# A change to a kernel

A Trainium2 kernel in Tile. Each change is traced through the code before it is run; then its result is given, and at the end why.

## The inputs

From the reference program:

~~~python
D_MODEL = 2048
BATCH = 1
SEQ = 256
DEPTH = 1
HEAD_DIM = 128
BRANCH_WIDTH = D_MODEL // 2
N_BRANCH = 3
PLE_DIM = 256
NORM_EPS = 1e-6
LRU_BLOCK = 64
LRU_BLOCKS = BRANCH_WIDTH // LRU_BLOCK
CONV_WIDTH = 4
LRU_C = 8.0
NSA_HEADS = BRANCH_WIDTH // HEAD_DIM
NSA_KV_HEADS = 2
NSA_GROUP = NSA_HEADS // NSA_KV_HEADS
NSA_KV_WIDTH = NSA_KV_HEADS * HEAD_DIM
CMP_BLOCK = 32
CMP_STRIDE = 16
CMP_HIDDEN = 256
SEL_BLOCK = 64
SEL_TOPK = 16
WINDOW = 512
NSA_Q_BLOCK = 32
FOX_HEADS = BRANCH_WIDTH // HEAD_DIM
FOX_Q_BLOCK = 128
FORGET_BIAS = 3.0
N_IN = sum(size for _, size in IN_SPLITS)
kernel_name = 'hybrid_rglru_nsa_fox_block'
~~~

The reference program's inputs, by name, type and shape:

~~~text
x: float32 [1, 256, 2048]
p: float32 [1, 1, 256, 256]
ln_gain: float32 [1, 2048]
w_in: float32 [1, 2048, 15904]
b_in: float32 [1, 15904]
conv_w: float32 [1, 4, 1024]
conv_b: float32 [1, 1024]
lru_wa: float32 [1, 16, 64, 64]
lru_ba: float32 [1, 1024]
lru_wx: float32 [1, 16, 64, 64]
lru_bx: float32 [1, 1024]
lru_lambda: float32 [1, 1024]
cmp_w1: float32 [1, 2, 4096, 256]
cmp_w2: float32 [1, 2, 256, 128]
cmp_pos: float32 [1, 2, 32, 128]
nsa_q_gain: float32 [1, 128]
nsa_k_gain: float32 [1, 128]
fox_q_gain: float32 [1, 128]
fox_k_gain: float32 [1, 128]
w_branch: float32 [1, 3, 1024, 2048]
w_out: float32 [1, 2048, 2048]
w_ple: float32 [1, 256, 2048]
ple_gain: float32 [1, 2048]
w_ple_gate: float32 [1, 2048, 2048]
~~~

## The kernel

This version passes the check below. Parts that the changes do not touch are left out, as marked.

~~~python
from collections import deque
from contextlib import ExitStack
import numpy as np
import concourse.bass as bass
import concourse.tile as tile
from concourse import mybir
from concourse._compat import with_exitstack
F32 = mybir.dt.float32
R32 = mybir.dt.float32r
AF = mybir.ActivationFunctionType
OP = mybir.AluOpType
AX = mybir.AxisListType
P = 128
D = 2048
S = 256
# ... lines 16 to 25 left out
KT = D // P
KW = 528
OFF = {}
# ... lines 29 to 37 left out
for _name, _n in (("ln_gain", 16), ("conv_w", 32), ("conv_b", 8), ("ba", 8), ("bx", 8), ("lam", 8),
                  ("nq", 1), ("nk", 1), ("fq", 1), ("fk", 1), ("pos", 64), ("lru_x", 8), ("cmp", 4),
                  ("lru_gate", 8), ("nsa_gate", 8), ("fox_gate", 8), ("merge", 48), ("ple", 16)):
# ... lines 41 to 50 left out
ROWS = [
    ("kk", 0, [("k_slc", 0, 256), ("k_win", 0, 256)]),
    ("vs", 0, [("v_slc", 0, 256), ("bgate", 0, 16)]),
    ("vs", 1, [("v_win", 0, 256), ("bgate", 16, 8), ("fox_f", 0, 8)]),
# ... lines 55 to 60 stand in the diff
    def item(kind, key, ks, n, src, rows=2, needs=(), starts=(), **more):
        return [dict(kind=kind, key=key, k=i, nk=rows, n=n, src=src, first=i == 0, last=i + rows == ks,
                     starts=starts if i == 0 else (),
                     needs=needs(i) if callable(needs) else needs if i == 0 else (), **more)
                for i in range(0, ks, rows)]
# ... lines 66 to 94 stand in the diff
        out += item("proj", c, 8, 512, ("w_branch", b, [(512 * j, 512)]),
                    needs=lambda k, b=b: (f"ysplit{b}{k // 2}",))
        if c == 3:
            out += cols("fox_gate", 0) + cols("fox_gate", 1)
    for j in range(4):
        out += item("out", j, KT, 512, ("w_out", None, [(512 * j, 512)]), needs=lambda k: (f"mt{k // 4}",))
    for c0, n in ((0, 512), (512, 512), (1024, 512), (1536, 256), (1792, 128), (1920, 128)):
        out += item("gate", (c0, n), KT, n, ("w_ple_gate", None, [(c0, n)]), rows=1024 // n,
                    needs=lambda k: (f"ht{k // 4}",))
    at = 0
# ... lines 105 to 108 left out
class Side:
    def __init__(self, banks, most):
        self.pending = deque()
        self.active = []
        self.urgent = []
# ... lines 114 to 119 stand in the diff
    def urge(self, name, gen):
# ... lines 121 to 128 stand in the diff
            for task in list(group):
                try:
                    moved |= bool(next(task[1]))
                except StopIteration:
                    self.done.add(task[0])
                    group.remove(task)
                    moved = True
        return moved or bool(self.pending and len(self.active) < self.most)
    def bank(self):
        while not self.free:
            yield False
        return self.free.pop(0)
    def pair(self):
        while True:
            for b in (0, 2):
                if b in self.free and b + 1 in self.free:
                    self.free.remove(b)
                    self.free.remove(b + 1)
# ... lines 147 to 153 stand in the diff
@with_exitstack
def block_kernel(ctx: ExitStack, tc: tile.TileContext, io):
    nc = tc.nc
    V, A, T, G = nc.vector, nc.scalar, nc.tensor, nc.gpsimd
    pool = lambda name, bufs=1, **k: ctx.enter_context(tc.tile_pool(name=name, bufs=bufs, **k))
    cp = pool("cp")
    wp = pool("wp")
    k8 = pool("k8", 11)
    k4 = pool("k4", 4)
    k2 = pool("k2", 9)
    k1 = pool("k1", 10)
    sp = pool("sp", 12)
    pp = pool("pp", 1, space=bass.MemoryType.PSUM)
    dp = pool("dp", 1, space=bass.MemoryType.DRAM)
    ctx.enter_context(tc.manual_schedule())
    uid = [0]
    def nm(s):
        uid[0] += 1
        return f"{s}_{uid[0]}"
    def big(shape, dt=F32, name="b8"):
        return k8.tile(shape, dt, tag="k8", name=nm("k8_" + name))
    def mid(shape, dt=F32, name="b4"):
        return k4.tile(shape, dt, tag="k4", name=nm("k4_" + name))
    def two(shape, dt=F32, name="b2"):
        return k2.tile(shape, dt, tag="k2", name=nm("k2_" + name))
    def one(shape, dt=F32, name="b1"):
        return k1.tile(shape, dt, tag="k1", name=nm("k1_" + name))
    def sml(shape, dt=F32, name="s"):
        return sp.tile(shape, dt, tag="sp", name=nm("sp_" + name))
# ... lines 183 to 185 left out
    pairs = [pp.tile([P, 2, 512], F32, name=f"pair{i}") for i in range(2)]
    def bk(b):
        return pairs[b // 2][:, b % 2, :]
    def bk2(b):
        return pairs[b // 2]
    side = Side(range(4), 2)
    def split(hi, lo, src, scale=None):
        if scale is None:
            A.activation(hi, src, AF.Copy)
            V.tensor_tensor(lo, src, f(hi), op=OP.subtract)
        else:
            A.activation(hi, src, AF.Copy, scale=scale)
            V.scalar_tensor_tensor(lo, src, scale, f(hi), op0=OP.mult, op1=OP.subtract)
    def mm3(out, lh, ll, rh, rl, start, stop):
        T.matmul(out, lh, rh, start=start, stop=False)
        T.matmul(out, lh, rl, start=False, stop=False)
        T.matmul(out, ll, rh, start=False, stop=stop)
    halves, total = plan()
    cuts = [h for h in halves if h["kind"] != "cmp"]
    for i, h in enumerate(halves):
        h["at"] = i
    for i, h in enumerate(cuts):
        h["nth"] = i
    wsrc = io["w"]
    assert total == wsrc.shape[0]
    def issue(h):
        m = h["nk"] * h["n"]
        raw = wp.tile([P, 1024], F32, tag="raw", bufs=RAW, name=nm("raw"))
        h["raw"] = raw
        nc.sync.dma_start(raw[:, :m], bass.AP(tensor=wsrc.tensor, offset=wsrc.offset + h["off"],
                                              ap=[[m, P], [1, m]]))
    def cut(h):
        m = h["nk"] * h["n"]
        wh = wp.tile([P, 1024], R32, tag="wh", bufs=3, name=nm("wh"))
        wl = wp.tile([P, 1024], R32, tag="wl", bufs=3, name=nm("wl"))
        split(wh[:, :m], wl[:, :m], h["raw"][:, :m])
        h["wh"] = wh[:, :m].rearrange("p (k n) -> p k n", n=h["n"])
        h["wl"] = wl[:, :m].rearrange("p (k n) -> p k n", n=h["n"])
    turn = [0]
    def by_rows(h, x):
# ... lines 226 to 229 left out
        for k in range(h["nk"]):
            hi, lo = x(h["k"] + k)
# ... lines 232 to 236 left out
    def by_cols(h, x):
        if h["first"]:
            turn[0] ^= 1
        nct = h["n"] // P
        out = [mains[2 * turn[0] + c // 2][:, (c % 2) * S:(c % 2 + 1) * S] for c in range(nct)]
        for k in range(h["nk"]):
            hi, lo = x(h["k"] + k)
            a, z = h["first"] and k == 0, h["last"] and k == h["nk"] - 1
            for c in range(nct):
                cs = slice(c * P, (c + 1) * P)
                mm3(out[c], h["wh"][:, k, cs], h["wl"][:, k, cs], hi, lo, a and c % 2 == 0, z and c % 2 == min(1, nct - 1))
        return out
    def banks_of(h):
        nct = h["n"] // P
        return [(mains[2 * turn[0] + q][:, :min(2, nct - 2 * q) * S], 2 * q, min(2, nct - 2 * q))
                for q in range((nct + 1) // 2)]
    def halves_of(pairs_):
        return lambda k: (pairs_[k // 8][0][:, k % 8, :], pairs_[k // 8][1][:, k % 8, :])
    st = {}
    pT = two([P, 2, S], name="pT")
    xT = [big([P, 8, S], name="xT") for _ in range(2)]
# ... lines 258 to 274 stand in the diff
    tri = mask2[:, 1, :]
    cmask = cst[:, CST["cmask"]:CST["cmask"] + 32].rearrange("p (t c) -> p t c", t=2)
    def vcol(name, i=0):
        return vec[:, VEC[name] + i:VEC[name] + i + 1]
    e_dram = dp.tile([P, KT, S], F32, name="e_dram")
    c_dram = dp.tile([8, S], F32, name="c_dram")
    half_n = cp.tile([P, 8], F32, name="half_n")
    ones = cp.tile([P, P], F32, name="ones")
    V.memset(half_n, -0.5)
    V.memset(ones, 1.0)
    def rsqrt(out, ss, n):
        V.tensor_scalar(out, ss, 1.0 / n, EPS, op0=OP.mult, op1=OP.add)
        rows, m = out.shape[0], out.shape[1]
        G.tensor_tensor(out, out, half_n[:rows, :m], op=OP.pow)
    def softplus(out, x, n):
        a, b, c, d = (sml([P, n], name="spl") for _ in range(4))
        V.scalar_tensor_tensor(a, x, -1.0, x, op0=OP.mult, op1=OP.max)
        A.activation(a, a, AF.Exp, scale=-1.0)
        V.tensor_scalar(b, a, 2.0, None, op0=OP.add)
        V.reciprocal(b, b)
        V.tensor_tensor(a, a, b, op=OP.mult)
        V.tensor_tensor(b, a, a, op=OP.mult)
        V.tensor_scalar(c, b, 1.0 / 17, None, op0=OP.mult)
        for m in (15, 13, 11, 9, 7, 5, 3):
            V.scalar_tensor_tensor(c, c, 1.0 / m, b, op0=OP.add, op1=OP.mult)
# ... lines 300 to 318 stand in the diff
        rsqrt(r, bk(b)[:, :4], D)
# ... lines 320 to 326 stand in the diff
        V.tensor_copy(out, bk(b)[:, S:])
        side.back(b)
        st[name] = out
    hn = [(big([P, 8, S], R32, name="hnh"), big([P, 8, S], R32, name="hnl")) for _ in range(2)]
# ... lines 331 to 333 left out
    gqf = cp.tile([P, 1], F32, name="gqf")
    bg = cp.tile([P, NT, 24], F32, name="bg")
    ff = cp.tile([P, NT, 8], F32, name="ff")
# ... lines 337 to 354 stand in the diff
        nl = sml([P, 8], name="nl")
        V.tensor_scalar(nl, vec[:, VEC["lam"]:VEC["lam"] + 8], -1.0, None, op0=OP.mult)
        softplus(spc, nl, 8)
        V.tensor_scalar(spn, spc, -8.0, None, op0=OP.mult)
        V.tensor_scalar(spc, spc, 8.0, None, op0=OP.mult)
        V.tensor_scalar(gqn, vcol("nq"), SCALE, None, op0=OP.mult)
        V.tensor_scalar(gqf, vcol("fq"), SCALE, None, op0=OP.mult)
        yield True
    def ple_chunk(h):
        j = h["key"]
        if j == 0:
            st["e"] = [big([P, 8, S], name="e") for _ in range(2)]
        for ap, c, m in banks_of(h):
            k = 4 * (j % 2) + c
# ... lines 369 to 375 stand in the diff
            if k % 2:
                yield True
        for i in range(2):
            G.dma_start(e_dram[:, 8 * i:8 * i + 8, :], e[i])
        yield True
    def silu_cols(dst, k0, out, name):
# ... lines 382 to 393 stand in the diff
        wd = mid([P, 2, 2, P], name="wd")
        G.dma_start(wd, io["wd"][:, 2 * i:2 * i + 2])
        for c in range(2):
            ct = 2 * i + c
            V.tensor_scalar(uc[:, c, :], u[:, ct, :], vcol("conv_w", 4 * ct + 3), vcol("conv_b", ct),
                            op0=OP.mult, op1=OP.add)
            for s in (1, 2, 3):
                V.scalar_tensor_tensor(uc[:, c, s:], u[:, ct, :S - s], vcol("conv_w", 4 * ct + 3 - s),
                                       uc[:, c, s:], op0=OP.mult, op1=OP.add)
            yield True
        split(uch, ucl, uc)
        yield True
# ... lines 406 to 413 stand in the diff
                    uch[:, c, :], ucl[:, c, :], True, True)
        yield True
        rec, inp, th = (two([P, 2, S], name="lru") for _ in range(3))
        for c in range(2):
            ct = 2 * i + c
            A.activation(rec[:, c, :], bk(b + c)[:, :S], AF.Sigmoid, bias=vcol("ba", ct))
            A.activation(inp[:, c, :], bk(b + c)[:, S:], AF.Sigmoid, bias=vcol("bx", ct))
        side.back(b, b + 1)
        yield True
        for c in range(2):
            ct = 2 * i + c
            A.activation(th[:, c, :], rec[:, c, :], AF.Tanh, scale=spc[:, ct:ct + 1])
        for c in range(2):
            ct = 2 * i + c
            A.activation(rec[:, c, :], rec[:, c, :], AF.Exp, scale=spn[:, ct:ct + 1])
        V.tensor_tensor(inp, inp, uc, op=OP.mult)
        yield True
        A.activation(uc, rec, AF.Square)
        V.scalar_tensor_tensor(th, uc, 1.0, th, op0=OP.add, op1=OP.mult)
        yield True
        A.activation(th, th, AF.Sqrt)
        V.tensor_tensor(th, th, inp, op=OP.mult)
        yield True
        for c in range(2):
# ... lines 438 to 444 stand in the diff
            src = z[:, 2 * kv:2 * kv + 2, :]
            win = bass.AP(tensor=src.tensor, offset=src.offset,
                          ap=[list(src.ap[0]), [1, NR], [S, 2], [16, NCMP]])
            pos = vec[:, VEC["pos"] + NR * kv:VEC["pos"] + NR * (kv + 1)]
            V.tensor_tensor(x.rearrange("p r (g i) -> p r g i", g=2), win,
                            pos[:, :, None, None].to_broadcast([P, NR, 2, NCMP]), op=OP.add)
            st["xs"].append(x)
            yield True
    def cmp_end():
        b = st["cmpb"]
        hp = bk(b)[:, :4 * 32].rearrange("p (q i) -> p q i", q=4)[:, :, :30]
        hid, sg = (one([P, 4, 30], name="hid") for _ in range(2))
# ... lines 457 to 463 stand in the diff
            for q in range(2):
                T.matmul(bk(b)[:NCMP, 256 + g * P:256 + (g + 1) * P], hid[:, 2 + q, g * NCMP:(g + 1) * NCMP],
                         w2[:, 1, q, :], start=q == 0, stop=q == 1)
        yield True
        split(vch, vcl, bk(b)[:NCMP, 256:512].rearrange("p (g d) -> p g d", g=2))
        ss, kc = sml([P, 1], name="kcs"), one([P, P], name="kc")
        A.activation(kc[:30, :], bk(b)[:30, 128:256], AF.Square, accum_out=ss[:30, :])
# ... lines 471 to 477 stand in the diff
        yield from side.wait("kk")
        split(st["kh"][:, :, 256:271], st["kl"][:, :, 256:271], src, vcol("nk"))
        side.back(b)
        yield True
    def norm_rows(z, n, dst):
        m = n // P
        ss = sml([P, NT, m], name="nss")
        for t in range(NT):
            junk = two([P, m, P], name="junk")
            A.activation(junk.rearrange("p h d -> p (h d)"), z[t], AF.Square)
            V.tensor_reduce(ss[:, t, :], junk, axis=AX.X, op=OP.add)
# ... lines 489 to 492 left out
        for t in range(NT):
            V.tensor_tensor(dst(t), z[t].rearrange("p (h d) -> p h d", h=m),
                            ss[:, t, :, None].to_broadcast([P, m, P]), op=OP.mult)
        yield True
    def kk_task(z):
        zn = [two([P, 4, P], name="zn") for _ in range(NT)]
# ... lines 499 to 504 stand in the diff
            yield True
            for g in range(2):
                src = bk(b)[:, g * S:(g + 1) * S].rearrange("p (t k) -> p t k", t=2)
                def to(x):
                    return bass.AP(tensor=x.tensor, offset=x.offset + g * KW + sw * P,
                                   ap=[list(x.ap[0]), [272, 2], [1, P]])
                split(to(st["kh"]), to(st["kl"]), src, vcol("nk"))
            side.back(b)
            yield True
    def nsa_task(g, pr, t):
        yield from side.wait(f"q{g}", "kks", "cmpend", "vec")
# ... lines 516 to 521 stand in the diff
        yield True
# ... lines 523 to 529 stand in the diff
                mm3(bk(b + 1)[:, :256], qh[:, a, :], ql[:, a, :], kh[:, g, 272:KW], kl[:, g, 272:KW], True, True)
        def views(p):
            return [bass.AP(tensor=p.tensor, offset=p.offset + w * P, ap=[list(p.ap[0]), [272, t + 1], [1, P]])
                    for w in range(2)]
        def soft(b, p, m, s):
            V.tensor_tensor_reduce(p[:, 256:272], bk(b)[:, 256:272], cmask[:, t, :], -1.0, FLOOR,
                                   OP.add, OP.min, m[:, 0:1])
            for w, pv in enumerate(views(p)):
# ... lines 538 to 543 left out
            A.activation(p[:, 256:272], p[:, 256:272], AF.Exp, bias=m[:, 0:1], scale=-1.0, accum_out=s[:, 0:1])
            for w, pv in enumerate(views(p)):
                A.activation(pv, pv, AF.Exp, bias=m[:, 1 + w:2 + w], scale=-1.0, accum_out=s[:, 1 + w:2 + w])
        def weigh(p, s, h):
# ... lines 548 to 551 left out
            for w, pv in enumerate(views(p)):
                V.tensor_scalar(pv, pv, s[:, 1 + w:2 + w], None, op0=OP.mult)
        ps = []
        for a in range(2):
            b = yield from (side.pair() if t else side.bank())
            scores(b, a)
            yield True
            p = k2.tile([P, KW], F32, tag="prob", bufs=PROB, name=nm("prob"))
            m, s = sml([P, 3], name="m"), sml([P, 3], name="sm")
            soft(b, p, m, s)
            side.back(*([b, b + 1] if t else [b]))
# ... lines 563 to 569 stand in the diff
            for i, c in enumerate((0, 128, 272, 400)[:nb]):
                T.transpose(bk(b)[:, i * P:(i + 1) * P], ps[a][:, c:c + P], ident)
# ... lines 572 to 584 stand in the diff
            rh = pth[:, i].rearrange("p a q -> p (a q)")
            rl = ptl[:, i].rearrange("p a q -> p (a q)")
            mm3(out, vh[:, sw, blk, g, :], vl[:, sw, blk, g, :], rh, rl, i == 0, False)
# ... lines 588 to 594 stand in the diff
        yield True
    def forget_task():
        yield from side.wait("vec")
# ... lines 598 to 604 stand in the diff
        yield True
# ... lines 606 to 612 stand in the diff
        V.tensor_scalar(cq.rearrange("p t h -> p (t h)"), bk(b)[:, :16], -1.0, None, op0=OP.mult)
        side.back(b)
        yield True
    def fox_task(h):
# ... lines 617 to 622 stand in the diff
        for i, x in enumerate((fq, fk)):
            for t in range(NT):
                T.transpose(bk(b)[:, i * S + t * P:i * S + (t + 1) * P], x[:, h, t, :], ident)
        yield True
        qh, ql, kh, kl = (one([P, S], R32, name="fx") for _ in range(4))
# ... lines 628 to 634 stand in the diff
        bias = two([P, 3 * P], name="fbias")
        V.scalar_tensor_tensor(bias[:, :P], nck[:, :P], cq[:, 0, h:h + 1], tri, op0=OP.add, op1=OP.add)
        V.scalar_tensor_tensor(bias[:, P:], nck, cq[:, 1, h:h + 1],
                               mask2.rearrange("p b k -> p (b k)"), op0=OP.add, op1=OP.add)
        yield True
        p = two([P, 3 * P], name="fprob")
        m, s = sml([P, 2], name="fm"), sml([P, 2], name="fs")
        cols = (slice(0, P), slice(P, 3 * P))
        for t in range(NT):
            V.tensor_tensor_reduce(p[:, cols[t]], bk(b)[:, cols[t]], bias[:, cols[t]], -1.0, FLOOR,
                                   OP.add, OP.min, m[:, t:t + 1])
            A.activation(p[:, cols[t]], p[:, cols[t]], AF.Exp, bias=m[:, t:t + 1], scale=-1.0, accum_out=s[:, t:t + 1])
# ... lines 647 to 650 left out
        for t in range(NT):
# ... lines 652 to 658 stand in the diff
        yield True
# ... lines 660 to 666 stand in the diff
        yield True
        A.activation(fq[:, h].rearrange("p t d -> p (t d)"), bk(b)[:, :S], AF.Copy)
        side.back(b)
# ... lines 670 to 675 stand in the diff
            if gate is not None:
                V.tensor_tensor(s, s, gate[:, i:i + 2, :], op=OP.mult)
            split(yh[:, i:i + 2, :], yl[:, i:i + 2, :], s)
            side.done.add(f"{name}{i // 2}")
            yield True
    def start(name):
        if name == "ysplit0":
            st["ys"] = (big([P, 8, S], R32, name="yh"), big([P, 8, S], R32, name="yl"))
            side.urge(name, y_split(name, st["yl"], [f"lru{q}" for q in range(4)]))
            for hh in range(8):
                side.add(f"fox{hh}", fox_task(hh))
        elif name == "ysplit1":
# ... lines 688 to 694 stand in the diff
            split(hi[:, k:k + 2, :], lo[:, k:k + 2, :], src[j // 2][:, k:k + 2, :], scale)
            yield True
    def rows_chunk(h, out):
        what, c, n, bias = h["what"], h["key"], h["n"], st["bias"]
        if what == "fox_v":
            if c == 0:
                st["fv"] = big([P, 8, NT, P], name="fv")
            for t in range(NT):
                V.tensor_tensor(st["fv"][:, 4 * c:4 * c + 4, t, :], out[t].rearrange("p (h d) -> p h d", h=4),
                                bias.rearrange("p (h d) -> p h d", h=4), op=OP.add)
            side.done.add(f"fv{c}")
            return
        z = [two([P, 512], name="z") for _ in range(NT)]
        for t in range(NT):
            V.tensor_tensor(z[t][:, :n], out[t], bias[:, :n], op=OP.add)
        if what == "kk":
# ... lines 711 to 716 left out
        elif what == "vs":
# ... lines 718 to 720 left out
            for t in range(NT):
                split(st["vh"][:, c, t], st["vl"][:, c, t], z[t][:, :256].rearrange("p (g d) -> p g d", g=2))
                b = bg[:, t, 16 * c:16 + 8 * c]
                A.activation(b, z[t][:, 256:272 - 8 * c], AF.Tanh, scale=0.5)
# ... lines 725 to 729 left out
        elif what == "nsa_q":
            if c == 0:
                st["qn"] = big([P, 8, NT, P], name="qn")
# ... lines 733 to 736 left out
        else:
            key = "fq" if what == "fox_q" else "fk"
            if c == 0:
                st[key] = big([P, 8, NT, P], name=key)
            side.add(f"{key}{c}", norm_rows(z, 512, lambda t: st[key][:, 4 * c:4 * c + 4, t, :]))
# ... lines 742 to 773 stand in the diff
    def proj_chunk(h):
        b, j = divmod(h["key"], 4)
        if b == 0 and j == 0:
            st["merged"] = [big([P, 8, S], name="merged") for _ in range(2)]
        for ap, c, _ in banks_of(h):
# ... lines 779 to 786 left out
        if b == 2:
            if j == 0:
                st["mt"] = [(big([P, 8, S], R32, name="mth"), big([P, 8, S], R32, name="mtl")) for _ in range(2)]
            side.urge(f"mt{j}", split_cols(f"mt{j}", st["mt"], st["merged"], j, 0.5))
    def out_chunk(h):
        j = h["key"]
        if j == 0:
            st["h"] = [big([P, 8, S], name="h") for _ in range(2)]
            st["ht"] = [(big([P, 8, S], R32, name="hth"), big([P, 8, S], R32, name="htl")) for _ in range(2)]
        for ap, c, m in banks_of(h):
# ... lines 797 to 799 left out
        side.urge(f"ht{j}", split_cols(f"ht{j}", st["ht"], st["h"], j))
    def gate_chunk(h):
        c0, n = h["key"]
        for ap, c, m in banks_of(h):
            k = c0 // P + c
            s = two([P, 2 * S], name="fin")[:, :m * S]
            A.activation(s, ap, AF.Tanh, scale=0.5)
            V.scalar_tensor_tensor(s, s, 1.0, st["ec"][:, c:c + m, :].rearrange("p a s -> p (a s)"),
                                   op0=OP.add, op1=OP.mult)
            V.tensor_tensor(s, s, st["h"][k // 8][:, k % 8:k % 8 + m, :].rearrange("p a s -> p (a s)"), op=OP.add)
            nc.sync.dma_start(io["out"][:, k:k + m, :], s.rearrange("p (a s) -> p a s", s=S))
    def before(h):
        if h["kind"] == "rows":
            st["bias"] = b = wp.tile([P, 512], F32, tag="bias", bufs=2, name=nm("bias"))
            src = io["b_in"]
            G.dma_start(b[:, :h["n"]], bass.AP(tensor=src.tensor, offset=src.offset + h["boff"],
                                               ap=[[0, P], [1, h["n"]]]))
        elif h["kind"] == "out":
            st["xc"] = mid([P, 4, S], name="xc")
            G.dma_start(st["xc"], io["xT"][:, 4 * h["key"]:4 * h["key"] + 4])
        elif h["kind"] == "gate":
            c0, n = h["key"]
            st["ec"] = mid([P, n // P, S], name="ec")
            G.dma_start(st["ec"], e_dram[:, c0 // P:(c0 + n) // P, :])
    def need(h):
        for name in h["needs"]:
            n = 0
            while name not in side.done:
                n += 1
                assert n < 2000, name
# ... lines 830 to 857 stand in the diff
        elif kind == "rows":
            out = by_rows(h, halves_of(hn))
        elif kind == "proj":
            by_cols(h, lambda k: (st["ys"][0][:, k, :], st["ys"][1][:, k, :]))
        elif kind == "out":
            by_cols(h, halves_of(st["mt"]))
        elif kind == "gate":
            by_cols(h, halves_of(st["ht"]))
        else:
            kv = h["key"]
            if h["first"] and kv == 0:
                while not side.free:
                    side.tick()
                st["cmpb"] = side.free.pop()
            raw = h["raw"].rearrange("p (k n) -> p k n", n=HID)
            for k in range(h["nk"]):
                for q in range(2):
                    T.matmul(bk(st["cmpb"])[:, (2 * kv + q) * 32:(2 * kv + q) * 32 + 30],
                             raw[:, k, q * P:(q + 1) * P], st["xs"][kv][:, h["k"] + k, :],
                             start=h["first"] and k == 0 and kv == 0 and q == 0,
                             stop=h["last"] and k == h["nk"] - 1 and kv == 1 and q == 1)
            if h["last"] and kv == 1:
                side.add("cmpend", cmp_end())
# ... lines 881 to 886 stand in the diff
                rows_chunk(h, out)
            elif kind == "proj":
                proj_chunk(h)
            elif kind == "out":
# ... lines 891 to 896 stand in the diff
    while side.tick():
        pass
    assert not side.active and not side.urgent
STALLS = []
RAW, LOADS, PROB = 6, 5, 4
def stream(arrays):
    parts = []
    for h in plan()[0]:
        name, i, seg = h["src"]
        w = arrays[name] if i is None else arrays[name][i]
        rows = slice(h["k"] * P, (h["k"] + h["nk"]) * P)
        w = np.concatenate([w[rows, a:a + m] for a, m in seg], axis=1)
        parts.append(w.reshape(h["nk"], P, h["n"]).transpose(1, 0, 2).ravel())
    return np.concatenate(parts)
# ... lines 911 to 920 left out
def kernel(x, p, ln_gain, w_in, b_in, conv_w, conv_b, lru_wa, lru_ba, lru_wx, lru_bx, lru_lambda,
# ... lines 922 to 927 left out
    bias = lambda nm, n: col(a(b_in)[OFF[nm]:OFF[nm] + n])
# ... lines 929 to 933 left out
    vec = np.concatenate([
# ... lines 935 to 941 left out
    ], axis=1)
# ... lines 943 to 956 left out
    io = {k[3:]: nc.dram_tensor(k, v.shape, F32, kind="ExternalInput").ap() for k, v in arrays.items()}
    io["out"] = nc.dram_tensor("out_0", (P, KT, S), F32, kind="ExternalOutput").ap()
# ... lines 959 to 962 left out
~~~

## The check

Each version is built for the chip and then run in the instruction-level simulator with its race detector on. The run must end, and the outputs must be finite and agree with the reference within bounds. A version can fail by a data race, a semaphore race, a deadlock, NaN or inf, wrong values, a read of memory that it has not written, or a refusal by the build. The simulator fills memory that was never written with NaN and refuses most reads of bytes that still belong to an earlier tile. Tile gives a tile its slot at its first write; tiles of one tag take their slots in the order in which the code first writes them, while other ready work may be reordered; a deadlock over slots is found when the kernel is built.

## Change 1, to the kernel above

~~~diff
--- before.py
+++ after.py
@@ -55,6 +55,10 @@
     ("nsa_q", 0, [("nsa_q", 0, 512)]),
     ("nsa_q", 1, [("nsa_q", 512, 512)]),
 ] + [(nm, c, [(nm, 512 * c, 512)]) for c in range(2) for nm in ("fox_q", "fox_k", "fox_v")]
+LAG = 2
+def lag():
+    for _ in range(LAG):
+        yield True
 def segments(cols):
     return [(OFF[nm] + a, n) for nm, a, n in cols]
 def plan():
@@ -66,29 +70,25 @@
     def cols(what, c, starts=(), parts=None):
         parts = parts or [(what, 512 * c, 512)]
         return item("cols", c, KT, 512, ("w_in", None, segments(parts)), what=what, starts=starts)
-    out = []
+    def rows(first, last):
+        for r in range(first, last):
+            what, c, parts = ROWS[r]
+            yield item("rows", c, KT, sum(m for _, _, m in parts), ("w_in", None, segments(parts)), what=what,
+                       boff=sum(m for _, _, ps in ROWS[:r] for _, _, m in ps))
+    out = cols("cmp", 0, parts=[("k_cmp", 0, 256), ("v_cmp", 0, 256)]) + cols("lru_x", 0) + cols("lru_x", 1)
+    base = cols("lru_gate", 0) + cols("lru_gate", 1)
+    for r in rows(0, 3):
+        base += r
     for j in range(4):
-        out += item("ple", j, 2, 512, ("w_ple", None, [(512 * j, 512)]))
-    out += cols("cmp", 0, parts=[("k_cmp", 0, 256), ("v_cmp", 0, 256)])
-    lru = [h for what in ("lru_x", "lru_gate") for c in range(2) for h in cols(what, c)]
+        base += item("ple", j, 2, 512, ("w_ple", None, [(512 * j, 512)]))
     cmp = [h for kv in range(2) for h in item("cmp", kv, NR, HID, ("cmp_w1", kv, [(0, HID)]), rows=4,
                                               needs=("cmpx",))]
-    out += lru[:4]
-    lru = lru[4:]
-    while lru:
-        out += lru[:2] if len(lru) <= 2 * len(cmp) else lru[:1]
-        lru = lru[2:] if len(lru) <= 2 * len(cmp) else lru[1:]
-        out += cmp[:1]
-        cmp = cmp[1:]
-    out += cmp
-    boff = 0
-    for what, c, parts in ROWS:
-        seg = segments(parts)
-        n = sum(m for _, m in seg)
-        out += item("rows", c, KT, n, ("w_in", None, seg), what=what, boff=boff)
-        boff += n
-        if what == "nsa_q":
-            out += cols("nsa_gate", c)
+    for i in range(0, len(base), 2):
+        out += base[i:i + 2] + cmp[i // 2:i // 2 + 1]
+    for c, r in enumerate(rows(3, 5)):
+        out += r + cols("nsa_gate", c)
+    for r in rows(5, len(ROWS)):
+        out += r
     for c in range(12):
         b, j = divmod(c, 4)
         out += cols("merge", c, starts=(f"ysplit{b}",) if j == 0 else ())
@@ -114,6 +114,7 @@
         self.most = most
         self.free = list(banks)
         self.used = []
+        self.now = 0
         self.done = set()
     def add(self, name, gen):
         self.pending.append((name, gen))
@@ -121,8 +122,9 @@
         self.urgent.append((name, gen))
     def tick(self):
         moved = bool(self.used)
-        self.free = sorted(self.free + self.used)
-        self.used = []
+        self.now += 1
+        self.free = sorted(self.free + [b for t, b in self.used if t <= self.now])
+        self.used = [(t, b) for t, b in self.used if t > self.now]
         while len(self.active) < self.most and self.pending:
             self.active.append(self.pending.popleft())
         for group in (self.urgent, self.active):
@@ -147,7 +149,7 @@
                     return b
             yield False
     def back(self, *banks):
-        self.used += banks
+        self.used += [(self.now + LAG, b) for b in banks]
     def wait(self, *names):
         while not all(n in self.done for n in names):
             yield False
@@ -258,17 +260,14 @@
     cst = cp.tile([P, N_CST], F32, name="cst")
     vec = cp.tile([P, N_VEC], F32, name="vec")
     w2 = cp.tile([P, 2, 2, P], F32, name="w2")
-    nc.sync.dma_start(pT, io["pT"])
+    def x_pair(i):
+        return xT[i // 4][:, 2 * (i % 4):2 * (i % 4) + 2, :]
     A.dma_start(vec, io["vec"])
+    for i in range(LOADS):
+        nc.sync.dma_start(x_pair(i), io["xT"][:, 2 * i:2 * i + 2])
+        issue(halves[i])
     A.dma_start(cst, io["cst"])
-    issue(halves[0])
-    nc.sync.dma_start(xT[0][:, :4, :], io["xT"][:, :4])
-    nc.sync.dma_start(xT[0][:, 4:, :], io["xT"][:, 4:8])
-    issue(halves[1])
-    nc.sync.dma_start(xT[1][:, :4, :], io["xT"][:, 8:12])
-    nc.sync.dma_start(xT[1][:, 4:, :], io["xT"][:, 12:])
-    for i in range(2, LOADS):
-        issue(halves[i])
+    G.dma_start(pT, io["pT"])
     G.dma_start(w2, io["w2"])
     ident = cst[:, CST["ident"]:CST["ident"] + 128]
     mask2 = cst[:, CST["mask"]:CST["mask"] + 256].rearrange("p (b k) -> p b k", b=2)
@@ -300,19 +299,19 @@
         V.scalar_tensor_tensor(c, c, 1.0, a, op0=OP.add, op1=OP.mult)
         V.tensor_scalar(d, x, 0.0, None, op0=OP.max)
         V.scalar_tensor_tensor(out, c, 2.0, d, op0=OP.mult, op1=OP.add)
-    def row_scales(name, tiles):
-        parts = []
-        for x in tiles:
-            sq = big([P, 8, S], name="sq")
-            q = one([P, S], name="sqs")
+    def squares(x, acc, first):
+        if first:
+            A.activation(acc, x, AF.Square)
+        else:
+            sq = two([P, 2, S], name="sq")
             A.activation(sq, x, AF.Square)
-            V.tensor_reduce(q, sq.rearrange("p k s -> p s k"), axis=AX.X, op=OP.add)
-            parts.append(q)
-            yield True
+            V.tensor_tensor(acc, acc, sq, op=OP.add)
+    def row_scales(name, acc):
         b = yield from side.bank()
+        yield from lag()
         for t in range(NT):
-            for i, q in enumerate(parts):
-                T.matmul(bk(b)[:, 2 * t:2 * t + 2], q[:, t * P:(t + 1) * P], ones[:, :2],
+            for i in range(2):
+                T.matmul(bk(b)[:, 2 * t:2 * t + 2], acc[:, i, t * P:(t + 1) * P], ones[:, :2],
                          start=i == 0, stop=i == 1)
         yield True
         r = sml([P, 4], name="rsc")
@@ -320,7 +319,7 @@
         dg = one([P, S], name="dg")
         for t in range(NT):
             V.tensor_scalar(dg[:, t * P:(t + 1) * P], ident, r[:, 2 * t:2 * t + 1], None, op0=OP.mult)
-        yield True
+        yield from lag()
         T.matmul(bk(b)[:, S:], ones, dg, start=True, stop=True)
         yield True
         out = one([P, S], name="rs")
@@ -337,18 +336,17 @@
     cq = cp.tile([P, NT, 8], F32, name="cq")
     vch, vcl = (cp.tile([NCMP, 2, P], R32, name=n) for n in ("vch", "vcl"))
     pTh, pTl = two([P, 2, S], R32, name="pTh"), two([P, 2, S], R32, name="pTl")
-    def hn_task():
-        yield from row_scales("rs", xT)
-        for k in range(KT):
-            x = xT[k // 8][:, k % 8, :]
-            A.activation(x, x, AF.Copy, scale=vcol("ln_gain", k))
-        yield True
-        for k in range(0, KT, 2):
-            ks = slice(k % 8, k % 8 + 2)
-            x = xT[k // 8][:, ks, :]
-            V.tensor_tensor(x, x, st["rs"][:, None, :].to_broadcast([P, 2, S]), op=OP.mult)
-            split(hn[k // 8][0][:, ks, :], hn[k // 8][1][:, ks, :], x)
-            yield True
+    xacc = two([P, 2, S], name="xacc")
+    def hn_first(i):
+        hi, lo = (t[:, 2 * (i % 4):2 * (i % 4) + 2, :] for t in hn[i // 4])
+        for k in range(2):
+            split(hi[:, k, :], lo[:, k, :], x_pair(i)[:, k, :], vcol("ln_gain", 2 * i + k))
+    def hn_again(i):
+        hi, lo = (t[:, 2 * (i % 4):2 * (i % 4) + 2, :] for t in hn[i // 4])
+        x = x_pair(i)
+        for k in range(2):
+            V.scalar_tensor_tensor(x[:, k, :], x[:, k, :], vcol("ln_gain", 2 * i + k), st["rs"], op0=OP.mult, op1=OP.mult)
+        split(hi, lo, x)
     def vec_task():
         a = VEC["lru_gate"]
         V.tensor_scalar(vec[:, a:], vec[:, a:], 0.5, None, op0=OP.mult)
@@ -369,7 +367,11 @@
             A.activation(st["e"][j // 2][:, k:k + m, :].rearrange("p a s -> p (a s)"), ap, AF.Copy)
     def ple_task():
         e = st["e"]
-        yield from row_scales("ers", e)
+        acc = two([P, 2, S], name="eacc")
+        for k in range(0, KT, 2):
+            squares(e[k // 8][:, k % 8:k % 8 + 2, :], acc, k == 0)
+            yield True
+        yield from row_scales("ers", acc)
         for k in range(KT):
             x = e[k // 8][:, k % 8, :]
             V.scalar_tensor_tensor(x, x, vcol("ple", k), st["ers"], op0=OP.mult, op1=OP.mult)
@@ -382,12 +384,15 @@
         for c, ps in enumerate(out):
             hb = vcol(name, k0 + c)
             t = one([P, S], name="th")
+            x = dst[:, k0 + c, :]
             A.activation(t, ps, AF.Tanh, bias=hb, scale=0.5)
-            x = dst[:, k0 + c, :]
-            V.tensor_scalar(x, ps, 0.5, hb, op0=OP.mult, op1=OP.add)
+            A.activation(x, ps, AF.Identity, bias=hb, scale=0.5)
             V.scalar_tensor_tensor(x, t, 1.0, x, op0=OP.add, op1=OP.mult)
+            if c % 2:
+                yield True
     def lru_task(i):
-        yield from side.wait("vec")
+        yield from side.wait("vec", "lru_x0", "lru_x1", f"gl{i // 2}")
+        yield True
         u, g = st["u"], st["gl"]
         uc, ucl = two([P, 2, S], name="uc"), two([P, 2, S], R32, name="ucl")
         uch = two([P, 2, S], R32, name="uch")
@@ -406,8 +411,8 @@
         wds = mid([P, 2, 2, 2, P], R32, name="wds")
         wdh, wdl = wds[:, 0], wds[:, 1]
         split(wdh, wdl, wd)
-        yield True
         b = yield from side.pair()
+        yield from lag()
         for c in range(2):
             for q in range(2):
                 mm3(bk(b + c)[:, q * S:(q + 1) * S], wdh[:, c, q, :], wdl[:, c, q, :],
@@ -438,7 +443,18 @@
             V.tensor_tensor_scan(inp[:, c, :], rec[:, c, :], th[:, c, :], 0.0, op0=OP.mult, op1=OP.add)
         V.tensor_tensor(st["yl"][:, 2 * i:2 * i + 2, :], inp, g[:, 2 * i:2 * i + 2, :], op=OP.mult)
         yield True
-    def cmp_task(z):
+    def unscaled(banks, dst, name, k0):
+        yield from side.wait("rs", "vec")
+        for ap, c, m in banks:
+            x = dst[:, c:c + m, :]
+            V.tensor_tensor(x, ap.rearrange("p (a s) -> p a s", s=S),
+                            st["rs"][:, None, :].to_broadcast([P, m, S]), op=OP.mult)
+            for i in range(c, c + m):
+                A.activation(dst[:, i, :], dst[:, i, :], AF.Identity, bias=vcol(name, k0 + i))
+            yield True
+    def cmp_task(banks):
+        z = mid([P, 4, S], name="zc")
+        yield from unscaled(banks, z, "cmp", 0)
         st["xs"] = []
         for kv in range(2):
             x = mid([P, NR, 2 * NCMP], name="xs")
@@ -457,7 +473,7 @@
         A.activation(sg, hp, AF.Tanh, scale=0.5)
         V.tensor_scalar(sg, sg, 1.0, 0.5, op0=OP.add, op1=OP.mult)
         V.tensor_tensor(hid, hp, sg, op=OP.mult)
-        yield True
+        yield from lag()
         for q in range(2):
             T.matmul(bk(b)[:30, 128:256], hid[:, q, :], w2[:, 0, q, :], start=q == 0, stop=q == 1)
         for g in range(2):
@@ -471,7 +487,7 @@
         rsqrt(ss[:30, :], ss[:30, :], HD)
         yield True
         V.tensor_scalar(kc[:30, :], bk(b)[:30, 128:256], ss[:30, :], None, op0=OP.mult)
-        yield True
+        yield from lag()
         T.transpose(bk(b)[:, :30], kc[:30, :], ident[:30, :30])
         yield True
         src = bk(b)[:, :30].rearrange("p (g i) -> p g i", g=2)
@@ -499,6 +515,7 @@
         yield from norm_rows(z, 512, lambda t: zn[t])
         for sw in range(2):
             b = yield from side.bank()
+            yield True
             for g in range(2):
                 for t in range(NT):
                     T.transpose(bk(b)[:, g * S + t * P:g * S + (t + 1) * P], zn[t][:, 2 * sw + g, :], ident)
@@ -516,6 +533,7 @@
         heads = [4 * g + 2 * pr, 4 * g + 2 * pr + 1]
         qn, kh, kl, vh, vl = st["qn"], st["kh"], st["kl"], st["vh"], st["vl"]
         nb = 2 * (t + 1)
+        yield True
         b = yield from side.bank()
         for a in range(2):
             T.transpose(bk(b)[:, a * P:(a + 1) * P], qn[:, heads[a], t, :], ident)
@@ -523,7 +541,7 @@
         qh, ql = one([P, 2, P], R32, name="qh"), one([P, 2, P], R32, name="ql")
         split(qh, ql, bk(b)[:, :S].rearrange("p (a q) -> p a q", a=2), gqn)
         side.back(b)
-        yield True
+        yield from lag()
         def scores(b, a):
             mm3(bk(b)[:, :272], qh[:, a, :], ql[:, a, :], kh[:, g, :272], kl[:, g, :272], True, True)
             if t:
@@ -563,7 +581,7 @@
             yield True
             weigh(p, s, heads[a])
             ps.append(p)
-        yield True
+        yield from lag()
         pth, ptl = mid([P, 4, 2, P], R32, name="pth"), mid([P, 4, 2, P], R32, name="ptl")
         for a in range(2):
             b = yield from side.bank()
@@ -572,13 +590,14 @@
             yield True
             split(pth[:, :nb, a, :], ptl[:, :nb, a, :], bk(b)[:, :nb * P].rearrange("p (i q) -> p i q", i=nb))
             side.back(b)
+        yield True
         b = yield from side.bank()
         for a in range(2):
             T.transpose(bk(b)[:16, 256 + a * P:256 + (a + 1) * P], ps[a][:, 256:272], ident)
         yield True
         pch, pcl = one([16, 2, P], R32, name="pch"), one([16, 2, P], R32, name="pcl")
         split(pch, pcl, bk(b)[:16, 256:512].rearrange("p (a q) -> p a q", a=2))
-        yield True
+        yield from lag()
         out = bk(b)[:, :S]
         for i in range(nb):
             blk, sw = divmod(i, 2)
@@ -588,7 +607,7 @@
         mm3(out, vch[:, g, :], vcl[:, g, :], pch[:NCMP].rearrange("p a q -> p (a q)"),
             pcl[:NCMP].rearrange("p a q -> p (a q)"), False, True)
         yield True
-        yield from side.wait(f"gaten{g}")
+        yield from side.wait(f"gn{g}")
         V.tensor_tensor(qn[:, heads[0]:heads[0] + 2, t, :], out.rearrange("p (a q) -> p a q", a=2),
                         st["gn"][:, heads[0]:heads[0] + 2, t * P:(t + 1) * P], op=OP.mult)
         side.back(b)
@@ -598,7 +617,7 @@
         x, lf = sml([P, 2 * 8], name="nf"), sml([P, 2 * 8], name="lf")
         V.tensor_scalar(x, ff.rearrange("p t h -> p (t h)"), -1.0, None, op0=OP.mult)
         softplus(lf, x, 16)
-        yield True
+        yield from lag()
         b = yield from side.bank()
         for t in range(NT):
             T.transpose(bk(b)[:8, t * P:(t + 1) * P], lf[:, 8 * t:8 * t + 8], ident)
@@ -606,7 +625,7 @@
         c = one([8, S], name="csum")
         V.tensor_tensor_scan(c, ones[:8, 0:1].to_broadcast([8, S]), bk(b)[:8, :S], 0.0, op0=OP.mult, op1=OP.add)
         G.dma_start(c_dram, c)
-        yield True
+        yield from lag()
         for t in range(NT):
             T.transpose(bk(b)[:, t * 8:(t + 1) * 8], c[:, t * P:(t + 1) * P], ident[:8, :8])
         yield True
@@ -617,6 +636,7 @@
         c = h // 4
         yield from side.wait(f"fq{c}", f"fk{c}", f"fv{c}", "forget", "vec")
         fq, fk, fv = st["fq"], st["fk"], st["fv"]
+        yield True
         nck = one([P, S], name="nck")
         G.dma_start(nck, bass.AP(tensor=c_dram.tensor, offset=c_dram.offset + h * S, ap=[[0, P], [1, S]]))
         b = yield from side.bank()
@@ -628,7 +648,7 @@
         split(qh, ql, bk(b)[:, :S], gqf)
         split(kh, kl, bk(b)[:, S:], vcol("fk"))
         side.back(b)
-        yield True
+        yield from lag()
         b = yield from side.bank()
         mm3(bk(b)[:, :P], qh[:, :P], ql[:, :P], kh[:, :P], kl[:, :P], True, True)
         mm3(bk(b)[:, P:P + S], qh[:, P:], ql[:, P:], kh, kl, True, True)
@@ -652,7 +672,7 @@
             V.tensor_scalar(p[:, cols[t]], p[:, cols[t]], s[:, t:t + 1], None, op0=OP.mult)
         vh, vl = (one([P, S], R32, name="fx") for _ in range(2))
         split(vh, vl, fv[:, h].rearrange("p t d -> p (t d)"))
-        yield True
+        yield from lag()
         b = yield from side.bank()
         for i in range(3):
             T.transpose(bk(b)[:, i * P:(i + 1) * P], p[:, i * P:(i + 1) * P], ident)
@@ -660,7 +680,7 @@
         pth, ptl = two([P, 3 * P], R32, name="fpth"), two([P, 3 * P], R32, name="fptl")
         split(pth, ptl, bk(b)[:, :3 * P])
         side.back(b)
-        yield True
+        yield from lag()
         b = yield from side.bank()
         mm3(bk(b)[:, :S], vh[:, :P], vl[:, :P], pth[:, :S], ptl[:, :S], True, False)
         mm3(bk(b)[:, P:S], vh[:, P:], vl[:, P:], pth[:, S:], ptl[:, S:], False, True)
@@ -670,6 +690,7 @@
         yield True
     def y_split(name, src, names, gate=None):
         yield from side.wait(*names)
+        yield True
         yh, yl = st["ys"]
         for i in range(0, 8, 2):
             s = src[:, i:i + 2, :]
@@ -688,7 +709,7 @@
             side.urge(name, y_split(name, st["qn"].rearrange("p h t q -> p h (t q)"), NSA))
         else:
             side.urge(name, y_split(name, st["fq"].rearrange("p h t q -> p h (t q)"),
-                                    [f"fox{q}" for q in range(8)], st["gf"]))
+                                    [f"fox{q}" for q in range(8)] + ["gf0", "gf1"], st["gf"]))
     def split_cols(name, dst, src, j, scale=None):
         hi, lo = dst[j // 2]
         for k in (4 * (j % 2), 4 * (j % 2) + 2):
@@ -742,32 +763,23 @@
     def cols_chunk(h, out):
         what, c = h["what"], h["key"]
         if what == "cmp":
-            z = mid([P, 4, S], name="zc")
-            for i, ps in enumerate(out):
-                A.activation(z[:, i, :], ps, AF.Identity, bias=vcol("cmp", i))
-            side.add("cmpx", cmp_task(z))
+            side.urge("cmpx", cmp_task(banks_of(h)))
         elif what == "lru_x":
             if c == 0:
                 st["u"] = big([P, 8, S], name="u")
-            for i, ps in enumerate(out):
-                A.activation(st["u"][:, 4 * c + i, :], ps, AF.Identity, bias=vcol("lru_x", 4 * c + i))
-        elif what == "lru_gate":
-            if c == 0:
-                st["gl"] = big([P, 8, S], name="gl")
-                st["yl"] = big([P, 8, S], name="yl")
-            silu_cols(st["gl"], 4 * c, out, what)
-            side.add(f"lru{2 * c}", lru_task(2 * c))
-            side.add(f"lru{2 * c + 1}", lru_task(2 * c + 1))
-        elif what == "nsa_gate":
-            if c == 0:
-                st["gn"] = big([P, 8, S], name="gn")
-            silu_cols(st["gn"], 4 * c, out, what)
-            side.done.add(f"gaten{c}")
-        elif what == "fox_gate":
-            if c == 0:
-                st["gf"] = big([P, 8, S], name="gf")
-            silu_cols(st["gf"], 4 * c, out, what)
+            side.urge(f"lru_x{c}", unscaled(banks_of(h), st["u"][:, 4 * c:4 * c + 4, :], "lru_x", 4 * c))
         else:
+            key = {"lru_gate": "gl", "nsa_gate": "gn", "fox_gate": "gf"}.get(what)
+            if key:
+                if c == 0:
+                    st[key] = big([P, 8, S], name=key)
+                side.urge(f"{key}{c}", silu_cols(st[key], 4 * c, out, what))
+                if what == "lru_gate":
+                    if c == 0:
+                        st["yl"] = big([P, 8, S], name="yl")
+                    side.add(f"lru{2 * c}", lru_task(2 * c))
+                    side.add(f"lru{2 * c + 1}", lru_task(2 * c + 1))
+                return
             st["mg"] = mg = [two([P, 2, S], name="mg") for _ in range(2)]
             for i, ps in enumerate(out):
                 A.activation(mg[i // 2][:, i % 2, :], ps, AF.Tanh, bias=vcol("merge", 4 * c + i), scale=0.5)
@@ -830,28 +842,33 @@
                 side.tick()
             if n:
                 STALLS.append((h["kind"], h["key"], h["k"], name, n))
-    split(pTh, pTl, pT)
-    cut(cuts[0])
-    cut(cuts[1])
+    side.add("vec", vec_task())
+    for i in range(2):
+        hn_first(i)
+        cut(cuts[i])
     ready, nth = 2, 0
-    side.add("hn", hn_task())
-    side.add("vec", vec_task())
     for i, h in enumerate(halves):
         if i + LOADS < len(halves):
+            if i + LOADS < 8:
+                nc.sync.dma_start(x_pair(i + LOADS), io["xT"][:, 2 * (i + LOADS):2 * (i + LOADS) + 2])
             issue(halves[i + LOADS])
         nth = h.get("nth", nth)
+        if i + 2 < 8:
+            hn_first(i + 2)
         while ready < len(cuts) and ready <= nth + 2 and cuts[ready]["at"] < i + LOADS:
             cut(cuts[ready])
             ready += 1
+        if i < 8:
+            squares(x_pair(i), xacc, i == 0)
+        if i == 8:
+            side.urge("rs", row_scales("rs", xacc))
         kind = h["kind"]
-        if kind == "cols" and "hn" not in side.done:
-            while "hn" not in side.done:
-                side.tick()
-            side.add("ple", ple_task())
         need(h)
         if h["first"]:
             before(h)
         if kind == "ple":
+            if h["first"] and h["key"] == 0:
+                split(pTh, pTl, pT)
             by_cols(h, lambda k: (pTh[:, k, :], pTl[:, k, :]))
         elif kind == "cols":
             out = by_cols(h, halves_of(hn))
@@ -881,6 +898,8 @@
         if h["last"]:
             if kind == "ple":
                 ple_chunk(h)
+                if h["key"] == 3:
+                    side.add("ple", ple_task())
             elif kind == "cols":
                 cols_chunk(h, out)
             elif kind == "rows":
@@ -891,6 +910,8 @@
                 out_chunk(h)
             elif kind == "gate":
                 gate_chunk(h)
+        if 16 <= i < 24:
+            hn_again(i - 16)
         for name in h["starts"]:
             start(name)
         side.tick()
~~~

### Trace

1. The hunks, in order.
- `LAG`, `lag()`: a helper that yields twice.
- `plan()`: order becomes cmp cols, lru_x 0 and 1, then `base` (lru_gate, ROWS 0-2, ple) with one cmp half per two, then nsa_q with gates, then fox rows.
- `Side`: `now`; returned banks become free two ticks later.
- Loads: xT in pairs beside the weights; `pT` on the GpSimd queue.
- `row_scales` takes an accumulator; `squares`, `hn_first`, `hn_again` replace `hn_task`; `xacc` is a new `k2` tile.
- `ple_task`: `eacc`. `silu_cols`: a generator, with Identity on ScalarE.
- `unscaled`: defers evacuation of the main banks for cmp and lru_x until `rs`.
- nsa, fox, forget, cmp_end and kk tasks: added yields.
- `cols_chunk`: evacuations become urgent tasks.
- Main loop: `hn_first`, `squares`, `row_scales` at i == 8, `hn_again` at 16..23, and ple started after key 3.

2. Half numbers. `cols` uses KT = 16 with rows=2, so each chunk is 8 halves: cmp 0-7, lru_x0 8-15, lru_x1 16-23, base from 24. These chunks have no needs, so `need` makes no ticks there. Each half makes one tick at its end, and a tick gives each task one `next(task[1])`. Tick numbers therefore equal i in this stretch.

3. Is hn written before its matmul? `hn_first(0)` and `hn_first(1)` come before the loop, and trip i writes pair i+2. `by_cols` at i reads `x(h["k"] + k)`, pair i. The x load for pair 5 is issued at i=0 and read by `hn_first(5)` at i=3. Closed by `if i + 2 < 8: hn_first(i + 2)`. The vec DMA is issued first, so the gain column has a tracked writer.

4. Does `vec_task` scaling at 0.5 disturb `ln_gain`? It covers `vec[:, a:]` from lru_gate, and the columns named before it are laid out earlier by the printed tuple. The Identity biases cmp and lru_x are also before it. In `silu_cols`, tanh takes 0.5·ps + hb, and Identity gives the same sum that the old `tensor_scalar` gave. Closed.

5. `row_scales("rs", xacc)`. Squares of pairs 0..7 are added at i=0..7; the first call writes acc whole. It is urged at i=8. Tick 8: a bank is free, first lag yield. Tick 9: second. Tick 10: the small matmuls. Tick 11: rsqrt, dg, first lag yield. Tick 12: second. Tick 13: `T.matmul(bk(b)[:, S:], ones, dg, ...)`. Tick 14: copy, `st[name] = out`, StopIteration, `rs` done.

6. `hn_again(i - 16)` first runs at i=16, so `st["rs"]` exists, stored at tick 14. It rewrites pair 0 after trip 16's matmuls have read pair 0, and lru_x1 finishes unscaled pair 7 at i=23 before `hn_again(7)`. Base from 24 reads the scaled hn. No key is missing here.

7. The deferred readers of the main banks. `cmpx` is urged at i=7 with `banks_of(h)`: n=512, nct=4, so two entries, `mains[2 * turn[0]]` and the next. `by_cols` flips `turn[0]` at each first half: cmp runs with turn 1 (mains 2 and 3), lru_x0 with turn 0 (mains 0 and 1), lru_x1 with turn 1 again (mains 2 and 3). Are both cmp banks read before half 16 writes them?

8. Urgent order is `cmpx`, then `rs`, by append. At tick 14 `cmpx` is polled first, finds `rs` absent and yields False; `rs` then finishes. At tick 15 `cmpx` passes `side.wait("rs", "vec")`, evacuates its first bank (c=0, m=2) and meets `yield True` inside the loop over banks. The second bank waits for tick 16.

9. Tick 16 comes at the end of trip 16, after `by_cols` has issued lru_x1's k=0 and 1 into mains 2 and 3. For c=2 in mains 3, `a and c % 2 == 0` gives start=True. The Trainium skill's PSUM page says that such a matmul clears the bank's written bits and overwrites; c=3 then finds clear bits and overwrites as well. All of mains 3 now holds lru_x1's first partial sums.

10. Does any line hold trip 16 back? cols halves carry no needs, and `by_cols` never asks `side.done`. Tile orders by the code's order, so the `V.tensor_tensor(x, ap...)` of tick 16 is a read after that write, not a guard against it. `zc` columns 2 and 3, the v_cmp channels, receive partial lru_x1 sums times rs. This follows on every schedule, since it lies in traced order. The read is ordered and the bytes were written, so neither a race nor NaN arises here.

11. Consequence: `cmp_task` with kv=1 builds `xs` from z[2:4]; the cmp matmuls carry it into hid, then `vch`/`vcl`, and into each nsa output. On a chip, large finite errors result.

12. lru_x0, for comparison: read at ticks 15 and 16, while its mains 0 and 1 are next written at i=24. lru_x1 is read at ticks 23 and 24, with mains 2 and 3 next written by lru_gate1, after lru_gate0 ends at 34. Safe.

13. `k2` slots (9). With cmpb holding bank 3, only pair (0,1) serves the lru tasks. Around i=58 the kk `z` pair comes while lru2 holds uc, rec, inp and th, lru3 holds uc, uch and ucl, and pT waits for ple: 8 + 2 = 10. Is this a deadlock? lru2's remaining steps need no new `k2` tile, so they can run and release slots if ready work is reordered. `manual_schedule` could tighten that; the printed lines do not settle it, so it remains a possible build deadlock.

14. `k8` (11): xT 2, hn 4, u, gl, yl, e 2 make exactly 11, and xT frees after `hn_again(7)` at i=23. No excess up to that point. Operands: `scalar_tensor_tensor` in `hn_again` has three SBUF operands, and `unscaled` reads one PSUM tensor. Legal.

15. Weighing: the second cmp bank is overwritten one tick before its read, on every schedule. The slot pressure of step 13 is only possible. The forecast is finite wrong values through compressed V.

Verdict before the run: it gives wrong values (chance of passing: 5 in 100).

### Result

The version deadlocked.

~~~text
DeadlockException: Deadlock detected!
Tile k4_wds_166_1476 (needed by I-1477, InstActivation from kernel.py::196) is waiting for a slot of tag 'k4' of pool 'k4' (bufs=4); all of that tag's slots are held by k4_wd_154_1379, k4_wd_158_1388, k4_xs_91_804, k4_xs_95_840.
Tile raw_179_1586 (needed by I-1587, InstDMACopy from kernel.py::217) is waiting for a slot of tag 'raw' of pool 'wp' (bufs=6); all of that tag's slots are held by raw_160_1412, raw_163_1446, raw_168_1482, raw_169_1492, raw_172_1534, raw_178_1571.
If the tiles on a line above must be live at the same time, raise bufs= for their tag or give some of them another tag.
  line 980, in kernel: with tile.TileContext(nc) as tc:
~~~

## Trying a fix

`wds_166` lacks a `k4` slot: two `wd` and both `xs` hold all four. `cmp` halves come once per two base halves, so kv=0 ends at half 47. But `lru_gate` 0 ends at 34 and both lru tasks write `wd` before 47. ScalarE stops at `wds`, later cuts stop, then TensorE, so `xs_91` stays; the full `raw` tag follows. The new interleave set it off. One `cmp` half per base half retires the first `xs` beforehand, adding no memory.

The same slip elsewhere: early `pT` makes ten `k2` tiles (step 13). Late `ple` holds `e`, and lags stretch nsa and fox, past later `k8` writes, likely with K and V in `k8`; waits before those writes supply room. Step 9's overwrite needs both banks evacuated in one tick.

~~~diff
--- before.py
+++ after.py
@@ -84,6 +84,6 @@
     cmp = [h for kv in range(2) for h in item("cmp", kv, NR, HID, ("cmp_w1", kv, [(0, HID)]), rows=4,
                                               needs=("cmpx",))]
-    for i in range(0, len(base), 2):
-        out += base[i:i + 2] + cmp[i // 2:i // 2 + 1]
+    for i in range(len(base)):
+        out += base[i:i + 1] + cmp[i:i + 1]
     for c, r in enumerate(rows(3, 5)):
         out += r + cols("nsa_gate", c)
@@ -268,5 +268,4 @@
         issue(halves[i])
     A.dma_start(cst, io["cst"])
-    G.dma_start(pT, io["pT"])
     G.dma_start(w2, io["w2"])
     ident = cst[:, CST["ident"]:CST["ident"] + 128]
@@ -452,5 +451,5 @@
             for i in range(c, c + m):
                 A.activation(dst[:, i, :], dst[:, i, :], AF.Identity, bias=vcol(name, k0 + i))
-            yield True
+        yield True
     def cmp_task(banks):
         z = mid([P, 4, S], name="zc")
@@ -865,8 +864,12 @@
         kind = h["kind"]
         need(h)
+        if h["last"]:
+            hold = {("nsa_q", 0): ["ple"], ("fox_q", 0): NSA, ("proj", 2): [f"fox{q}" for q in range(8)]}
+            need(dict(h, needs=hold.get((h.get("what", kind), h["key"]), ())))
         if h["first"]:
             before(h)
         if kind == "ple":
             if h["first"] and h["key"] == 0:
+                G.dma_start(pT, io["pT"])
                 split(pTh, pTl, pT)
             by_cols(h, lambda k: (pTh[:, k, :], pTl[:, k, :]))
~~~

The first `xs` is read out at half 39, before `wd`; then one `xs`, two `wd` and one `wds` make four, and each split frees a `wd`. Without `pT` the `k2` peak is 4 + 3 + 2 = 9. The waits keep `k8` within eleven: `e` before `qn`, nsa before `fq`, fox before the second `merged`. The cmp banks are read at tick 15. The exact counts leave no margin, and left-out allocations may break one. Chance of passing: 60 in 100.

The patched version passed the check.

The run confirms that the patched version builds and passes; it was not run on a chip. By the count of halves and ticks, the interleave cures the `k4` deadlock. The interleave, `hold`, the later `pT` load and the moved `yield` were not tested alone, and K and V in `k8` is a guess at left-out lines. Given up are the early `pT` load, the wider spread of cmp halves and some overlap at three waits. Main-bank reuse still rests on tick counts; `need` could wait for each reader.

## Why change 1 failed

In a program-ordered schedule, a tile's first write must not wait for a release that, through data or through the order of other queues, needs an instruction behind that write in its own queue. The rule comes from the slot count of a tag and from the queues running in code order. Before the change, nine cmp halves preceded the end of `lru_gate` 0, and kv=0 has eight, so the first `xs` was already spent and the lru tiles fitted.

On a chip. The build stops while the instructions are being ordered, so no program exists and nothing reaches a chip.

The trace in hindsight. No step counted `k4`. Step 13 counted only `k2` near i=58, left its suspicion open, and step 15 then ranked it as "only possible". The printed code was enough: the two `xs` are first written at ticks 17 and 18, and holding the live ranges 17 to 47 and 18 to 71 against tick 40, where `wds` is written, gives five tiles for four slots. A deadlock found at build also comes before any wrong value, so the ranking in step 15 was wrong.

Steps 8 and 9, which decide the overwrite, recount correctly: `cmpx` reads its second bank at tick 16, after `lru_x1` has issued its first matmuls into it. That fault appears real but was hidden, and it was not run. The patched version does not have it: with the `yield True` after the loop in `unscaled`, both banks are read at tick 15. The suspicion of step 13 was not run alone either.

To carry over. When a change reorders a plan or postpones the readers of a tile, recount every slot tag whose live ranges have moved against each other, above all at the tick where concurrent tasks each hold a tile and ask for the next. Check whether the releasing reads lie behind the blocked write.
